# A change to a kernel

A Trainium2 kernel in Tile for eight cores. Each change is traced through the code before it is run; then its result is given, and at the end why.

## The inputs

From the reference program:

~~~python
D_MODEL = 1024
BATCH = 1
SEQ = 1024
DEPTH = 1
HEAD_DIM = 64
POOL_WINDOWS = (2, 4, 8, 16)
POOL_GROUP_DIM = D_MODEL // 16
POOL_DIM = len(POOL_WINDOWS) * POOL_GROUP_DIM
ATTN_GROUPS = ((128, 1), (512, 4), (2048, 16))
N_ATTN_HEADS = (D_MODEL - POOL_DIM) // HEAD_DIM
HEADS_PER_GROUP = N_ATTN_HEADS // len(ATTN_GROUPS)
ATTN_DIM = N_ATTN_HEADS * HEAD_DIM
D_MIX = POOL_DIM + ATTN_DIM
D_IN = POOL_DIM + 3 * ATTN_DIM
D_FF = 64 * int(math.ceil(8 * D_MODEL / (3 * 64)))
RMS_EPS = 1e-6
kernel_name = "hymba_pool_dilated_alibi_macaron"
_drawn_inputs = setup_float32
def setup_float32(seed: int = 0) -> dict:
    key = jax.random.key(0)
    ks = jax.random.split(key, 20)
    f32 = jnp.float32
    def nrm(k, shape, fan_in):
        return jax.random.normal(k, shape, f32) * (fan_in ** -0.5)
    def gain(k, n):
        return 1.0 + 0.02 * jax.random.normal(k, (DEPTH, n), f32)
    return {
        "x": jax.random.normal(ks[0], (BATCH, SEQ, D_MODEL), f32),
        "g_ffn1_pre": gain(ks[1], D_MODEL),
        "w1_gate": nrm(ks[2], (DEPTH, D_MODEL, D_FF), D_MODEL),
        "w1_up": nrm(ks[3], (DEPTH, D_MODEL, D_FF), D_MODEL),
        "w1_down": nrm(ks[4], (DEPTH, D_FF, D_MODEL), D_FF),
        "g_ffn1_post": gain(ks[5], D_MODEL),
        "g_mix_pre": gain(ks[6], D_MODEL),
        "w_in": nrm(ks[7], (DEPTH, D_MODEL, D_IN), D_MODEL),
        "w_pool_lin": nrm(ks[8], (DEPTH, len(POOL_WINDOWS), POOL_GROUP_DIM, POOL_GROUP_DIM), POOL_GROUP_DIM),
        "pool_scale": gain(ks[9], POOL_DIM),
        "w_out": nrm(ks[10], (DEPTH, D_MIX, D_MODEL), D_MIX),
        "g_mix_post": gain(ks[11], D_MODEL),
        "g_ffn2_pre": gain(ks[12], D_MODEL),
        "w2_gate": nrm(ks[13], (DEPTH, D_MODEL, D_FF), D_MODEL),
        "w2_up": nrm(ks[14], (DEPTH, D_MODEL, D_FF), D_MODEL),
        "w2_down": nrm(ks[15], (DEPTH, D_FF, D_MODEL), D_FF),
        "g_ffn2_post": gain(ks[16], D_MODEL),
    }
def setup_float32(seed=0):
    import zlib
    import numpy as np
    out = dict(_drawn_inputs(seed))
    spreads = {}
    factors = {'g_ffn1_pre': 3.802,
     'g_ffn1_post': 5.631,
     'g_mix_pre': 3.698,
     'pool_scale': 12.003,
     'g_mix_post': 11.96,
     'g_ffn2_pre': 20.5,
     'g_ffn2_post': 36.563}
    for name, (base, spread) in spreads.items():
        noise = np.random.default_rng([zlib.crc32(name.encode()), seed]).standard_normal(out[name].shape)
        drawn = base * np.exp(spread * noise) if base else spread * noise
        out[name] = __import__('jax').numpy.asarray(drawn.astype(out[name].dtype))
    for name, factor in factors.items():
        out[name] = (out[name] * factor).astype(out[name].dtype)
    return out
def setup_inputs():
    return {k: jnp.asarray(v).astype(jnp.bfloat16) for k, v in setup_float32(0).items()}
~~~

## The kernel

This version passes the check below. Parts that the changes do not touch are left out, as marked.

~~~python
import numpy as np
import ml_dtypes
from concourse import mybir
import concourse.bass as bass
from concourse.replica_groups import get_cc_xor_peer_info, get_hbm_peer
BF = mybir.dt.bfloat16
F32 = mybir.dt.float32
ALU = mybir.AluOpType
ACT = mybir.ActivationFunctionType
GROUPS = [list(range(8))]
FF = 1376
PIECES = [(0, 256), (256, 640), (640, 1024), (1024, 1376)]
FCH = [(i * 128, min(FF, i * 128 + 128)) for i in range(11)]
NEG = -1e30
WARM0 = 14
FZ = 304
def input_shard_spec():
    return {
        "x": (None, ("core_a", "core_b"), None),
        "w1_gate": (None, None, "hbm"),
        "w1_up": (None, None, "hbm"),
        "w1_down": (None, "hbm", None),
# ... lines 23 to 28 left out
def seg0(b):
    return min(max(2 * b - 1, 0), 12)
def rank_tables():
    bias = np.full((8, 128, 2, 2, 768), NEG, np.float32)
    pool = np.zeros((8, 128, 2, 2, 256), np.float32)
    slopes = [2.0 ** (-8.0 * (i + 1) / 12) for i in range(12)]
    p = np.arange(128)
    for r in range(8):
        jj, sg = r // 4, r % 4
        for jp in range(2):
            j = 2 * jj + jp
            w = 2 ** (j + 1)
            for h in range(2):
                iq = 128 * h + p
                t = 4 * iq + sg
                b = 4 * h + p // 32
                m0 = np.array([seg0(x) for x in b])
                tk = 64 * m0[:, None] + np.arange(256)[None, :]
                d = np.abs(tk - t[:, None])
                bias[r, :, h, jp, 0:256] = np.where(d <= 64, -slopes[j] * d * 8, NEG)
                ik = np.arange(256)[None, :]
                d = np.abs(ik - iq[:, None])
                bias[r, :, h, jp, 256:512] = np.where(d <= 64, -slopes[4 + j] * 4 * d * 8, NEG)
                bias[r, :, h, jp, 512:768] = np.where(d % 4 == 0, -slopes[8 + j] * 4 * d * 8, NEG)
            for i in range(256):
                t = 4 * i + sg
                b = i // 32
                lo = min(max(t - w // 2, 0), 1024)
                hi = min(max(t - w // 2 + w, 0), 1024)
                m0 = seg0(b)
                for tk in range(lo, hi):
                    kk = tk - 64 * m0
                    pool[r, kk % 128, jp, kk // 128, i] += 1.0 / (hi - lo)
                kk = t - 64 * m0
                pool[r, kk % 128, jp, kk // 128, i] -= 1.0
    tab = np.concatenate([bias.reshape(8, 128, 3072), pool.reshape(8, 128, 1024)], axis=2)
    return tab.reshape(1024, 4096).astype(ml_dtypes.bfloat16)
def kernel(tc, ins, outs):
    nc = tc.nc
    out = outs[0][0]
    tab = nc.inline_tensor(rank_tables(), "rank_tab")
    idt = nc.inline_tensor(np.eye(128, dtype=ml_dtypes.bfloat16), "ident")
    V, S, PE, GP = nc.vector, nc.scalar, nc.tensor, nc.gpsimd
    with (
        tc.sbuf_pool(name="wp", bufs=1) as wp,
        tc.sbuf_pool(name="cp", bufs=1) as cp,
        tc.sbuf_pool(name="ap", bufs=2) as ap,
        tc.manual_schedule(),
    ):
        psums = [tc.psum_pool(name="mm", bufs=5), tc.psum_pool(name="aux", bufs=2), tc.psum_pool(name="st", bufs=1)]
        mmp, auxp, stp = [q.__enter__() for q in psums]
        x_in = ins["x"][0]
        xs = cp.tile([128, 2, 1024], BF, name="xs", tag="A")
# ... lines 82 to 85 left out
        ones = cp.tile([128, 512], BF, name="ones")
        V.memset(ones[:], 1.0)
        eps = cp.tile([128, 1], F32, name="eps")
        V.memset(eps[:], 1e-6)
        wl = cp.tile([128, 128], BF, name="wl")
        V.memset(wl[:], 0.0)
        g0b = cp.tile([128, 1024], BF, name="g0b", tag="act")
        ident = cp.tile([128, 128], BF, name="ident")
        nc.sync.dma_start(out=ident[:], in_=idt[:, :])
        nc.sync.dma_start(out=g0b[:], in_=ins["g_ffn1_pre"][0:1, :].to_broadcast([128, 1024]))
        pid = nc.sync.partition_id()
        def warm(dst, n, k):
            for _ in range(k):
                PE.matmul(dst, ones[:, 0:128], ones[:, 0:n], start=True, stop=True)
        wt = auxp.tile([128, 512], F32, name="wt", tag="aux")
        warm(wt[:], 512, WARM0)
        tick = cp.tile([1, 64], BF, name="tick")
        ticks = [0]
        hist = []
        def load(dst, src, lag=None):
            if lag and len(hist) % 2 == 0:
                pace(hist[-lag])
            nc.sync.dma_start(out=dst, in_=src)
            hist.append(dst[0:1, 0, 0:1] if len(dst.shape) == 3 else dst[0:1, 0:1])
        def pace(ap_):
            n = ticks[0]
            ticks[0] += 1
            nc.sync.dma_start(out=tick[0:1, n : n + 1], in_=ap_)
        gall = cp.tile([41, 128], BF, name="gall")
        def load_gu(pre, n, lst, lag=None, gate=False):
            a, b = PIECES[n]
            for key in ("gate", "up"):
                t = wp.tile([128, 8, b - a], BF, name=f"{pre}{key}{n}", tag=f"{key}{n}")
                src = ins[f"{pre}_{key}"][0].rearrange("(c p) f -> p c f", p=128)
                if gate:
                    GP.tensor_copy(t[0:1, 0, 0:2], mr[0:1, 0, 0, 0:2])
                    gate = False
                for c0 in (0, 4):
                    load(t[:, c0 : c0 + 4, :], src[:, c0 : c0 + 4, a:b], lag)
                lst[key].append(t)
        def load_down(pre, lst, lag=None):
            for f, (a, b) in enumerate(FCH):
                t = wp.tile([128, 1024], BF, name=f"{pre}down{f}", tag=f"down{f}")
                lst["down"].append(t)
                load(t[0 : b - a, :], ins[f"{pre}_down"][0][a:b, :], lag)
        w1 = {"gate": [], "up": [], "down": []}
        w2 = {"gate": [], "up": [], "down": []}
        for n in range(4):
            load_gu("w1", n, w1)
            if n == 1:
                for q, k in enumerate(["g_ffn1_post", "g_mix_pre", "g_mix_post", "g_ffn2_pre", "g_ffn2_post"]):
                    nc.sync.dma_start(out=gall[8 * q : 8 * q + 8, :], in_=ins[k][0].rearrange("(c p) -> c p", p=128))
                nc.sync.dma_start(out=gall[40:41, :], in_=ins["pool_scale"][:, :])
        load_down("w1", w1)
        wz = []
        for n in range(5):
            t = wp.tile([128, 8, 512], BF, name=f"wz{n}", tag=f"wz{n}")
            wz.append(t)
            src = ins["w_in"][0].rearrange("(c p) f -> p c f", p=128)
            lag = 4 if n >= 2 else None
            if n < 4:
                for c0 in (0, 2, 4, 6):
# ... lines 148 to 152 left out
        rt = cp.tile([128, 4096], BF, name="rt")
# ... lines 154 to 158 left out
        def load_wo(a, b):
            for k in range(a, b):
                t = wp.tile([128, 1024], BF, name=f"wo{k}", tag=f"down{k}")
                if k == 4:
                    GP.tensor_copy(t[0:1, 0:2], zrq[0:1, 0, 1, 0:2])
                load(t[:], ins["w_out"][0][128 * k : 128 * k + 128, :], 4)
                wo.append(t)
        load_wo(0, 4)
        p1 = cp.tile([128, 2, 8, 64], BF, name="p1", tag="p")
        r1 = cp.tile([128, 2, 8, 64], BF, name="r1")
        zrq = cp.tile([128, 8, 2, 144], BF, name="zrq")
        zrv = cp.tile([128, 8, 2, 160], BF, name="zrv")
        ms = cp.tile([128, 8, 4, 32], BF, name="ms")
        mr = cp.tile([128, 8, 4, 32], BF, name="mr")
        h2s = cp.tile([128, 2, 8, 64], BF, name="h2s")
        h2r = cp.tile([128, 2, 8, 64], BF, name="h2r")
        def piece_of(f):
            a, b = FCH[f]
            pi = next(i for i, (pa, pb) in enumerate(PIECES) if pa <= a < pb)
            return pi, a - PIECES[pi][0], b - a
        def gate_up256(w, hT, dst):
            def mms(pg, f, es, which=(0, 1)):
                pi, o, m = piece_of(f)
                rhs = hT[:, es, :, :, :].rearrange("p e u c t -> p (e u) c t")
                for k in which:
                    wt_ = (w["gate"], w["up"])[k]
                    lo = 256 * k + 128 * es.start
                    for c in range(8):
                        PE.matmul(pg[0:m, lo : lo + 128 * (es.stop - es.start)], wt_[pi][:, c, o : o + m], rhs[:, :, c, :], start=(c == 0), stop=(c == 7))
            def evac(pg, f):
                m = piece_of(f)[2]
                sg = ap.tile([128, 256], BF, name="sg", bufs=3)
                S.activation(sg[0:m, :], pg[0:m, 0:256], ACT.Silu)
                V.tensor_tensor(dst[0:m, f].rearrange("p a b -> p (a b)"), sg[0:m, :], pg[0:m, 256:512], ALU.mult)
            pgs = [mmp.tile([128, 512], F32, name="pg", tag="mm") for _ in range(2)]
            for k in range(2):
                for f in range(2):
                    mms(pgs[f], f, slice(0, 1), (k,))
            for f in range(2):
                mms(pgs[f], f, slice(1, 2))
                evac(pgs[f], f)
            for f in range(2, 11):
                pg = mmp.tile([128, 512], F32, name="pg", tag="mm")
                mms(pg, f, slice(0, 2))
                evac(pg, f)
        FG = [(0, 4), (4, 8), (8, 10), (10, 11)]
        def gu_mm(w, rhs, grp):
            pg = mmp.tile([128, 512], F32, name="pg", tag="mm")
            for n, f in enumerate(range(*grp)):
                pi, o, m = piece_of(f)
                for q, wt in ((0, w["gate"]), (1, w["up"])):
                    lo = 256 * q + 64 * n
                    for c in range(8):
                        PE.matmul(pg[0:m, lo : lo + 64], wt[pi][:, c, o : o + m], rhs[:, c, :], start=(c == 0), stop=(c == 7))
            return pg
        def gu_ev(pg, grp, dst, e, u, r=None):
            k = grp[1] - grp[0]
            m = piece_of(grp[0])[2]
            v = pg[0:m, :].rearrange("p (q f t) -> p q f t", q=2, f=4)[:, :, 0:k, :]
            if r is not None:
                t = ap.tile([128, 2, 4, 64], BF, name="gut")
                V.tensor_tensor(t[0:m, :, 0:k], v, r[0:m].unsqueeze(1).unsqueeze(1).to_broadcast([m, 2, k, 64]), ALU.mult)
                v = t[0:m, :, 0:k, :]
            sg = ap.tile([128, 256], BF, name="sg", bufs=3)
            sgv = sg[0:m, :].rearrange("p (f t) -> p f t", f=4)[:, 0:k, :]
            S.activation(sgv, v[:, 0], ACT.Silu)
            V.tensor_tensor(dst[0:m, grp[0] : grp[1], e, 64 * u : 64 * u + 64], sgv, v[:, 1], ALU.mult)
        def down(w, act, e, lo, n, between=None):
            pt = mmp.tile([128, 512], F32, name="pt", tag="mm")
            for c in range(8):
                if between and c in between:
                    between[c]()
                for f, (a, b) in enumerate(FCH):
                    PE.matmul(
                        pt[:, c * n : (c + 1) * n],
                        w["down"][f][0 : b - a, 128 * c : 128 * c + 128],
                        act[0 : b - a, f, e, lo : lo + n],
                        start=(f == 0),
                        stop=(f == 10),
                    )
            return pt[:, 0 : 8 * n].rearrange("p (c t) -> p c t", c=8)
        HV = (slice(0, 4), slice(4, 8))
        def square(y, sq=None, hv=slice(0, 8)):
            if sq is None:
                sq = ap.tile([128, 8, y.shape[2]], BF, name=f"sq{y.shape[2]}", tag="sq")
            S.activation(sq[:, hv], y[:, hv], ACT.Square)
            return sq
        def rstd(sq, tag):
            n = sq.shape[2]
            pst = stp.tile([128, 64], F32, name="pst", tag="st")
            for c in range(8):
                PE.matmul(pst[:, 0:n], ones[:, 0:128], sq[:, c, :], start=(c == 0), stop=(c == 7))
            l = ap.tile([128, n], F32, name=f"lnv{n}", tag="lnv")
            S.activation(l[:], pst[:, 0:n], ACT.Ln, scale=1.0 / 1024, bias=eps[:])
            r = ap.tile([128, n], BF, name=f"rr{n}{tag}", tag="rr" + tag)
            S.activation(r[:], l[:], ACT.Exp, scale=-0.5)
            return r
        def bc(r, k=8):
            return r[:].unsqueeze(1).to_broadcast([128, k, r.shape[1]])
        def gained(y, gain, name):
            n = y.shape[2]
            t = ap.tile([128, 8, n], BF, name=f"{name}{n}", tag=name)
            V.tensor_tensor(t[:], y, gain[:, :, 0:n], ALU.mult)
            return t
        def residual(yg, r, res, dst):
            V.tensor_tensor(yg[:], yg[:], bc(r), ALU.mult)
            V.tensor_tensor(dst, yg[:], res, ALU.add)
        with tc.collective(replica_groups=GROUPS, shared_outs=[r1[:], zrq[:], zrv[:], mr[:], h2r[:]], sems=9) as cc:
            sems = list(cc.sems)
            def pair_send(dst, src):
                sem = sems.pop(0)
                for arm in tc.SwitchCoreId([mybir.EngineType.Pool], n=128):
                    pr = get_hbm_peer(arm.pa)
                    cc.remote_dma(dst, src, remote_sem=sem, pid=pr.peer_pid, routing_id=pr.peer_routing_id, dma_engine_mask=pr.peer_dma_mask)
                cc.wait_inc(sem, 16, acquire=[dst])
            def bcast(dst, src, **kw):
                sem = sems.pop(0)
                inc = cc.remote_dma_broadcast_einops(dst, src, remote_sem=sem, **kw)
                cc.wait_inc(sem, inc, acquire=[dst])
            hT = cp.tile([128, 2, 2, 8, 64], BF, name="hT", tag="C")
            xT = cp.tile([128, 2, 8, 64], BF, name="xT")
            rs = cp.tile([128, 2], F32, name="rs")
            ss = cp.tile([128, 2], F32, name="ss")
            hs = cp.tile([128, 2, 1024], BF, name="hs", tag="B")
            sqs = cp.tile([128, 1024], BF, name="sqs", tag="vtu")
            def transposed(src, dst, cp_):
                tp = auxp.tile([128, 1024], BF, name="tp", tag="aux")
                for c in range(8):
                    PE.transpose(tp[:, 128 * c : 128 * c + 128], src[:, 128 * c : 128 * c + 128], ident[:])
                for u in range(2):
                    cp_(
                        dst(u).rearrange("p c (s i) -> p c s i", s=4),
                        tp[:].rearrange("p (c u i s) -> p u c s i", c=8, u=2, s=4)[:, u],
                    )
# ... lines 293 to 298 left out
            V.tensor_scalar(hs[:, 0, :], hs[:, 0, :], rs[:, 0:1], None, ALU.mult)
            V.tensor_tensor(hs[:, 1, :], xs[:, 1, :], g0b[:], ALU.mult)
            V.tensor_scalar(hs[:, 1, :], hs[:, 1, :], rs[:, 1:2], None, ALU.mult)
            for e in range(2):
                transposed(hs[:, e, :], lambda u: hT[:, e, u], (S.copy, V.tensor_copy)[e])
            S.preload_act_table_set("silu_and_others")
            act1 = cp.tile([128, 11, 2, 128], BF, name="act1", tag="act")
            gate_up256(w1, hT, act1)
            S.preload_act_table_set("natural_log_exp_and_others")
            gs = cp.tile([128, 41], F32, name="gs")
            gp = auxp.tile([128, 1024], BF, name="gp", tag="aux")
            PE.transpose(gp[:, 0:41], gall[0:41, :], ident[0:41, 0:41])
            V.tensor_copy(gs[:], gp[:, 0:41])
            G = [None]
            for n in range(5):
                t = cp.tile([128, 8, 64], BF, name=f"G{n}")
                (V if n < 2 else GP).tensor_scalar(t[:], gs[:, 8 * n : 8 * n + 8].unsqueeze(2).to_broadcast([128, 8, 64]), 0.5 if n in (0, 4) else 1.0, None, ALU.mult)
                G.append(t)
            transposed(xs[:, 0, :], lambda u: xT[:, u], V.tensor_copy)
            def send_partner(w, act, u, ps, rs_):
                pt = down(w, act, 1, 64 * u, 64)
                S.copy(ps[:, u], pt)
                pair_send(rs_[:, u], ps[:, u])
            def own_sum(w, act, lo, n, rs_, between=None):
                pt = down(w, act, 0, lo, n, between)
                y = ap.tile([128, 8, n], BF, name=f"y{n}", tag="y")
                sq = None
                o = lo % 64
                for hv in HV:
                    V.tensor_tensor(y[:, hv], pt[:, hv], rs_[:, lo // 64, hv, o : o + n], ALU.add)
                    sq = square(y, sq, hv)
                return y, sq
            x1 = cp.tile([128, 2, 8, 64], BF, name="x1")
            zq = cp.tile([128, 2, 8, 144], BF, name="zq", tag="A")
            zv = cp.tile([128, 2, 8, 160], BF, name="zv", tag="act")
            QK = [(256, 0), (512, 1), (768, 2), (1024, 5), (1280, 3), (1536, 4)]
            VU = [(1792, 3), (2048, 0), (2304, 1), (0, 2)]
            uv = cp.tile([128, 2, 8, 2, 64], BF, name="uv", tag="B")
            cl5 = cp.tile([128, 5, 8, 2, 16], BF, name="cl5")
            def chunk(dst, col, xg):
                col = (col - 256) % 2560
                for c in range(8):
                    PE.matmul(dst, wz[col // 512][:, c, col % 512 : col % 512 + 128], xg[:, c, :], start=(c == 0), stop=(c == 7))
            def qk_mm(xg, between):
                pts = [mmp.tile([128, 512], F32, name="pq", tag="mm") for _ in range(2)]
# ... lines 344 to 349 left out
            def vu_mm(xg, items, pt=None):
                if pt is None:
                    pt = auxp.tile([128, 512], F32, name="pvu", tag="aux")
                for col, n in items:
                    for jj in range(2):
                        chunk(pt[:, 256 * jj + 64 * n : 256 * jj + 64 * n + 64], col + 128 * jj, xg)
                return pt
            def spread(dst, src, r, nc_, nf, copy=True):
                V.tensor_tensor(
                    dst[:, :, 0 : 16 * nc_].rearrange("p s (n i) -> p s n i", n=nc_),
# ... lines 360 to 372 left out
            def qk_ev(u, pts, r):
                for jj in range(2):
                    spread(zq[:, u, 4 * jj : 4 * jj + 4, :], pts[jj], r, 5, 1)
                bcast(zrq[:, :, u, :], zq[:, u], rearrange="R p S f -> S p R f")
            def vu_ev(u, pt, r):
                for jj in range(2):
                    spread(zv[:, u, 4 * jj : 4 * jj + 4, :], pt[:, 256 * jj : 256 * jj + 256], r, 2, 2, copy=False)
                v = zv[:, u].rearrange("p (j s) f -> p j s f", j=2)[:, :, :, 32:160]
                V.tensor_copy(v[:, :, 1:4], v[:, :, 0:1].to_broadcast([128, 2, 3, 128]))
                bcast(zrv[:, :, u, :], zv[:, u], rearrange="R p S f -> S p R f")
            def q_stage(u):
                V.tensor_copy(cl5[:, 0:3, :, u, :], zrq[:, :, u, 0:48].rearrange("p r (n i) -> p n r i", n=3))
            def v_stage(u):
                GP.tensor_copy(uv[:, 0, :, u, :], zrv[:, :, u, 32:96])
                GP.tensor_copy(cl5[:, 3:5, :, u, :], zrv[:, :, u, 0:32].rearrange("p r (n i) -> p n r i", n=2))
            send_partner(w1, act1, 0, p1, r1)
            y0, sq0 = own_sum(w1, act1, 0, 64, r1)
            yg0 = gained(y0[:], G[1], "yg")
            send_partner(w1, act1, 1, p1, r1)
            ra0 = rstd(sq0, "a")
            residual(yg0, ra0, xT[:, 0], x1[:, 0])
            xg0 = gained(x1[:, 0], G[2], "xg")
            sqb0 = square(x1[:, 0])
# ... lines 396 to 398 left out
            hold = []
            def chain_1a():
                ra1 = rstd(sq1, "a")
                residual(yg1, ra1, xT[:, 1], x1[:, 1])
                hold.append(gained(x1[:, 1], G[2], "xg"))
                hold.append(square(x1[:, 1]))
            def chain_1b():
                hold.append(rstd(hold[1], "c"))
# ... lines 407 to 422 left out
            def v_stage2(u):
                V.tensor_copy(uv[:, 1, :, u, :], zrv[:, :, u, 96:160])
            KO = [80, 48, 64]
# ... lines 426 to 431 left out
            vt = cp.tile([128, nv + 4, 128], BF, name="vt", tag="C")
            ut = cp.tile([128, nv, 128], BF, name="ut", tag="vtu")
# ... lines 434 to 437 left out
            def scores(h, jp, fill=0):
                sl = slice(64 * jp, 64 * jp + 64)
                ps = scp.tile([128, 1024], F32, name="ps", tag="ps")
                warm(ps[:, 768:1024], 256, fill)
                for bb in range(4):
                    b = 4 * h + bb
                    PE.matmul(ps[32 * bb : 32 * bb + 32, 0:256], clf[sl, 0, 32 * b : 32 * b + 32], zseg[sl, seg0(b) : seg0(b) + 4, KO[0] : KO[0] + 64], start=True, stop=True)
                PE.matmul(ps[:, 256:512], clf[sl, 1, 128 * h : 128 * h + 128], zseg[sl, :, KO[1] : KO[1] + 16], start=True, stop=True)
                PE.matmul(ps[:, 512:768], clf[sl, 2, 128 * h : 128 * h + 128], zseg[sl, :, KO[2] : KO[2] + 16], start=True, stop=True)
                sb = ap.tile([128, 768], F32, name="sb")
                mx = ap.tile([128, 1], F32, name="mx")
                o = (h * 2 + jp) * 768
                V.tensor_tensor_reduce(sb[:], ps[:, 0:768], rt[:, o : o + 768], -0.125, 3e38, ALU.add, ALU.min, mx[:])
                return sb, mx
            def expo(sm):
                sb, mx = sm
                pb = ap.tile([128, 768], BF, name="pb")
                den = ap.tile([128, 1], F32, name="den")
                S.activation(pb[:], sb[:], ACT.Exp, scale=-1.0, bias=mx[:], accum_out=den[:])
                return pb, den
            def normalize(pd):
                pb, den = pd
                rd = ap.tile([128, 1], F32, name="rd")
                V.reciprocal(rd[:], den[:])
                V.tensor_scalar(pb[:], pb[:], rd[:], None, ALU.mult)
            def p_transposed(pd, cp_):
                pb, _ = pd
                pp = tap.tile([128, 1024], BF, name="pp", tag="ta")
                for k in range(6):
                    PE.transpose(pp[:, 128 * k : 128 * k + 128], pb[:, 128 * k : 128 * k + 128], ident[:])
                pT = ap.tile([128, 6, 128], BF, name="pT", bufs=4)
                cp_(pT[:], pp[:, 0:768].rearrange("p (k q) -> p k q", k=6))
                return pT
            def lin_u(part, cp_):
                ms_ = m0s[4 * part : 4 * part + 4]
                pu = tap.tile([128, 512], F32, name="pu", tag="ta")
# ... lines 474 to 476 left out
            VS = [uvf[:, 1, 64 * m : 64 * m + 128] for m in m0s] + [clf[:, 3 + g, 128 * k : 128 * k + 128] for g in range(2) for k in range(2)]
            def values(a, b, cp_):
                pv = tap.tile([128, 1024], BF, name="pv", tag="ta")
                for q in range(a, b):
                    PE.transpose(pv[:, 128 * (q - a) : 128 * (q - a) + 128], VS[q], ident[:])
                cp_(vt[:, a:b, :], pv[:, 0 : 128 * (b - a)].rearrange("p (n d) -> p n d", d=128))
            def mixed(h, PT):
                if h == 0:
                    po = pop.tile([128, 4, 128], F32, name="po", tag="po")
                else:
                    po = scp.tile([128, 1024], F32, name="po2", tag="ps")[:, 0:512].rearrange("p (a b) -> p a b", a=4)
# ... lines 488 to 495 left out
                for jp in range(2):
                    sl = slice(64 * jp, 64 * jp + 64)
                    for bb in range(4):
                        b = 4 * h + bb
                        for k in range(2):
                            vi = vidx[seg0(b) + 2 * k]
                            PE.matmul(po[sl, 1, 32 * bb : 32 * bb + 32], vt[:, vi, sl], PT[jp][:, k, 32 * bb : 32 * bb + 32], start=(k == 0), stop=(k == 1))
                    for g in range(2):
                        for k in range(2):
                            PE.matmul(po[sl, 2 + g, :], vt[:, nv + 2 * g + k, sl], PT[jp][:, 2 + 2 * g + k, :], start=(k == 0), stop=(k == 1))
                S.activation(ms[:, 4 * h : 4 * h + 4, 0, :], po[:, 0, :].rearrange("p (r i) -> p r i", r=4), ACT.Copy, scale=gs[:, 40:41])
                V.tensor_copy(ms[:, 4 * h : 4 * h + 4, 1:4, :], po[:, 1:4, :].rearrange("p n (r i) -> p r n i", r=4))
            a00 = scores(0, 0, 3)
            a01 = scores(0, 1)
# ... lines 510 to 512 left out
            normalize(a00)
            a01 = expo(a01)
            a10 = scores(1, 0)
            t00 = p_transposed(a00, S.copy)
            normalize(a01)
            v_stage2(0)
# ... lines 519 to 539 left out
            psums = [tc.psum_pool(name="mm2", bufs=5), tc.psum_pool(name="aux2", bufs=2), tc.psum_pool(name="st2", bufs=1)]
            mmp, auxp, stp = [q.__enter__() for q in psums]
            x2 = cp.tile([128, 2, 8, 64], BF, name="x2")
            act2 = cp.tile([128, 11, 2, 128], BF, name="act2", tag="act")
            def w_out(u, between=None):
                def rhs_of(n, jj):
                    v = mr[:, 4 * jj : 4 * jj + 4, n, 16 * u : 16 * u + 16]
                    return v if u == 0 else v.rearrange("p s (v i) -> p v s i", v=2)
                sq = ap.tile([128, 8, 64], BF, name="sqo", tag="sq")
                yg = ap.tile([128, 8, 64], BF, name="ygo", tag="yg")
                pts = []
                for half in range(2):
                    if half and between:
                        between()
                    pt = mmp.tile([128, 512], F32, name="pt", tag="mm")
                    pts.append(pt[:, 0:256].rearrange("p (c t) -> p c t", c=4))
                    for c in range(4 * half, 4 * half + 4):
                        for k in range(8):
                            n, jj = k // 2, k % 2
                            PE.matmul(pt[:, 64 * (c % 4) : 64 * (c % 4) + 64], wo[k][:, 128 * c : 128 * c + 128], rhs_of(n, jj), start=(k == 0), stop=(k == 7))
                    S.activation(sq[:, HV[half]], pts[half], ACT.Square)
                def gains():
                    for half in range(2):
                        V.tensor_tensor(yg[:, HV[half]], pts[half], G[3][:, HV[half]], ALU.mult)
                return sq, yg, gains
            wt = mmp.tile([128, 512], F32, name="wt", tag="mm")
            warm(wt[:], 512, 5)
            sq0, yg0, gn0 = w_out(0)
            gn0()
            hold = []
            def chain_a0():
                ra0 = rstd(sq0, "a")
                residual(yg0, ra0, x1[:, 0], x2[:, 0])
                hold.append(gained(x2[:, 0], G[4], "xg"))
            sq1, yg1, gn1 = w_out(1, chain_a0)
            wt = mmp.tile([128, 512], F32, name="wt", tag="mm")
            warm(wt[:], 512, 4)
            hold.append(square(x2[:, 0]))
            xg0, sqb0 = hold
            gn1()
            rb0 = rstd(sqb0, "b")
            ra1 = rstd(sq1, "a")
            V.tensor_tensor(h2s[:, 0], xg0[:], bc(rb0), ALU.mult)
            pair_send(h2r[:, 0], h2s[:, 0])
            V.tensor_tensor(yg1[:], yg1[:], bc(ra1), ALU.mult)
            for v in range(2):
                V.tensor_tensor(
                    x2[:, 1, :, 32 * v : 32 * v + 32].rearrange("p c (s i) -> p c s i", s=4),
                    yg1[:, :, 32 * v : 32 * v + 32].rearrange("p c (s i) -> p c s i", s=4),
                    x1[:, 1].rearrange("p c (s v i) -> p v c s i", s=4, v=2)[:, v],
                    ALU.add,
                )
            xg1 = gained(x2[:, 1], G[4], "xg")
            sqb1 = square(x2[:, 1])
            pgs = [gu_mm(w2, xg0, FG[0])]
            rb1 = rstd(sqb1, "c")
            V.tensor_tensor(h2s[:, 1], xg1[:], bc(rb1), ALU.mult)
            S.preload_act_table_set("silu_and_others")
            for n, grp in enumerate(FG):
                if n:
                    pgs.append(gu_mm(w2, xg0, grp))
                gu_ev(pgs[n], grp, act2, 0, 0, rb0)
            pair_send(h2r[:, 1], h2s[:, 1])
        fs = cp.tile([64, 3, 1024], BF, name="fs", tag="B")
        p2 = cp.tile([128, 2, 8, 64], BF, name="p2", tag="p")
        r2 = cp.tile([128, 2, 8, 64], BF, name="r2")
        ev = [[wp.tile([128, 8, 512], BF, name=f"ev{u}{k}", tag=f"wz{2 * u + k}") for k in range(2)] for u in range(2)]
        for u in range(2):
            for k in range(2):
                GP.memset(ev[u][k][0:64], 0.0)
        evs = [[ev[u][k][0:64].rearrange("p a b -> p (a b)").rearrange("p (r d) -> p r d", r=4) for k in range(2)] for u in range(2)]
        load_down("w2", w2, 5)
        with tc.collective(replica_groups=GROUPS, shared_outs=[r2[:]] + [e_[0:64] for ee in ev for e_ in ee], sems=5) as cc:
            sems = list(cc.sems)
            PARTS = [(0, 64), (64, 32), (96, 32)]
            def gather0(q, src):
                lo, n = PARTS[q]
                u, p0 = lo // 64, lo % 64
                sem = sems.pop(0)
                dst = [evs[u][k][p0 : p0 + n] for k in range(2)]
                for arm in tc.SwitchCoreId([mybir.EngineType.Pool], n=128):
                    r = arm.logical % 8
                    if r == 0:
                        inc = sum(get_cc_xor_peer_info(arm.logical + z, z, node_id_4=arm.node_id_4).peer_dma_mask.bit_count() for z in range(1, 8))
                        cc.wait_inc(sem, inc, acquire=[ev[u][0][p0 : p0 + n], ev[u][1][p0 : p0 + n]])
                    else:
                        to = get_cc_xor_peer_info(arm.logical, r, node_id_4=arm.node_id_4)
                        cc.remote_dma(
                            dst[r // 4][:, r % 4, :], src, remote_sem=sem, pid=to.peer_pid, routing_id=to.peer_routing_id,
                            dma_engine_mask=to.peer_dma_mask,
                        )
                ov = out.rearrange("(r p) d -> p r d", p=128)[lo : lo + n]
                nc.sync.dma_start(out=ov[:, 0, :], in_=src)
                nc.sync.dma_start(out=ov[:, 1:4, :], in_=dst[0][:, 1:4, :])
                nc.sync.dma_start(out=ov[:, 4:8, :], in_=dst[1])
            def finish_out(q, yg, r):
                lo, n = PARTS[q]
                u, o = lo // 64, lo % 64
                x3 = ap.tile([128, 8, n], BF, name=f"x3n{n}", tag="x3n")
                def halves():
                    for hv in HV:
                        V.tensor_tensor(yg[:, hv], yg[:, hv], bc(r, 4), ALU.mult)
                        V.tensor_tensor(
                            x3[:, hv].rearrange("p c (i s) -> p c s i", s=4),
                            yg[:, hv].rearrange("p c (s i) -> p c s i", s=4),
                            x2[:, u, hv, o : o + n].rearrange("p c (s i) -> p c s i", s=4),
                            ALU.add,
                        )
                def trans():
                    for half, cp_ in ((0, S.copy), (1, V.tensor_copy)):
                        tp = auxp.tile([128, 1024], BF, name="tp", tag="aux")
                        for c in range(4):
                            PE.transpose(tp[0:n, 128 * c : 128 * c + 128], x3[:, 4 * half + c, :], ident[:])
                        cp_(fs[0:n, q, 512 * half : 512 * half + 512], tp[0:n, 0:512])
                    gather0(q, fs[0:n, q, :])
                return halves, trans
            for grp in FG:
                gu_ev(gu_mm(w2, h2r[:, 0], grp), grp, act2, 1, 0)
            S.preload_act_table_set("natural_log_exp_and_others")
            send_partner(w2, act2, 0, p2, r2)
            y0, sq0 = own_sum(w2, act2, 0, 64, r2)
            yg0 = gained(y0[:], G[5], "yg")
            pgs = [gu_mm(w2, h2s[:, 1], FG[0])]
            ra0 = rstd(sq0, "a")
            S.preload_act_table_set("silu_and_others")
            halves0, trans0 = finish_out(0, yg0, ra0)
            halves0()
            for n, grp in enumerate(FG):
                if n:
                    pgs.append(gu_mm(w2, h2s[:, 1], grp))
                gu_ev(pgs[n], grp, act2, 0, 1)
                if n == 1:
                    trans0()
            for grp in FG:
                gu_ev(gu_mm(w2, h2r[:, 1], grp), grp, act2, 1, 1)
            S.preload_act_table_set("natural_log_exp_and_others")
            send_partner(w2, act2, 1, p2, r2)
            y1, sq1 = own_sum(w2, act2, 64, 32, r2)
            yg1 = gained(y1[:], G[5], "yg")
            hold = []
            def chain_1a():
                ra1 = rstd(sq1, "a")
                halves1, trans1 = finish_out(1, yg1, ra1)
                halves1()
                hold.append(trans1)
            y2, sq2 = own_sum(w2, act2, 96, 32, r2, {4: chain_1a})
            yg2 = gained(y2[:], G[5], "yg")
            hold[0]()
            ra2 = rstd(sq2, "a")
            wt = mmp.tile([128, 512], F32, name="wt", tag="mm")
            warm(wt[:], 512, 3)
            halves2, trans2 = finish_out(2, yg2, ra2)
            halves2()
            trans2()
# ... lines 694 to 696 left out
~~~

## The check

Each version is built for the chip and then run in the instruction-level simulator with its race detector on. The run must end, and the outputs must be finite and agree with the reference within bounds. A version can fail by a data race, a semaphore race, a deadlock, NaN or inf, wrong values, a read of memory that it has not written, or a refusal by the build. The simulator fills memory that was never written with NaN and refuses most reads of bytes that still belong to an earlier tile. Tile gives a tile its slot at its first write; tiles of one tag take their slots in the order in which the code first writes them, while other ready work may be reordered; a deadlock over slots is found when the kernel is built.

## Change 1, to the kernel above

~~~diff
--- before.py
+++ after.py
@@ -68,6 +68,8 @@
     out = outs[0][0]
     tab = nc.inline_tensor(rank_tables(), "rank_tab")
     idt = nc.inline_tensor(np.eye(128, dtype=ml_dtypes.bfloat16), "ident")
+    sel_np = np.concatenate([np.tile(np.eye(t), (128 // t, 128 // t)) for t in (64, 32)], axis=1)
+    selt = nc.inline_tensor(sel_np.astype(np.float32), "sel_tab")
     V, S, PE, GP = nc.vector, nc.scalar, nc.tensor, nc.gpsimd
     with (
         tc.sbuf_pool(name="wp", bufs=1) as wp,
@@ -111,7 +113,7 @@
             n = ticks[0]
             ticks[0] += 1
             nc.sync.dma_start(out=tick[0:1, n : n + 1], in_=ap_)
-        gall = cp.tile([41, 128], BF, name="gall")
+        gall = cp.tile([33, 128], BF, name="gall")
         def load_gu(pre, n, lst, lag=None, gate=False):
             a, b = PIECES[n]
             for key in ("gate", "up"):
@@ -133,9 +135,9 @@
         for n in range(4):
             load_gu("w1", n, w1)
             if n == 1:
-                for q, k in enumerate(["g_ffn1_post", "g_mix_pre", "g_mix_post", "g_ffn2_pre", "g_ffn2_post"]):
+                for q, k in enumerate(["g_ffn1_post", "g_mix_pre", "g_mix_post", "g_ffn2_pre"]):
                     nc.sync.dma_start(out=gall[8 * q : 8 * q + 8, :], in_=ins[k][0].rearrange("(c p) -> c p", p=128))
-                nc.sync.dma_start(out=gall[40:41, :], in_=ins["pool_scale"][:, :])
+                nc.sync.dma_start(out=gall[32:33, :], in_=ins["pool_scale"][:, :])
         load_down("w1", w1)
         wz = []
         for n in range(5):
@@ -164,6 +166,13 @@
                 load(t[:], ins["w_out"][0][128 * k : 128 * k + 128, :], 4)
                 wo.append(t)
         load_wo(0, 4)
+        sel = cp.tile([128, 2, 128], F32, name="sel")
+        nc.sync.dma_start(out=sel[:], in_=selt[:, :].rearrange("p (a b) -> p a b", a=2))
+        gt = cp.tile([128, 768], BF, name="gt")
+        for T, w0 in ((64, 0), (32, 512)):
+            W = 8 * T
+            for q in range(128 // T):
+                nc.sync.dma_start(out=gt[T * q : T * q + T, w0 : w0 + W], in_=ins["g_ffn2_post"][0:1, W * q : W * q + W].to_broadcast([T, W]))
         p1 = cp.tile([128, 2, 8, 64], BF, name="p1", tag="p")
         r1 = cp.tile([128, 2, 8, 64], BF, name="r1")
         zrq = cp.tile([128, 8, 2, 144], BF, name="zrq")
@@ -202,9 +211,11 @@
                 mms(pg, f, slice(0, 2))
                 evac(pg, f)
         FG = [(0, 4), (4, 8), (8, 10), (10, 11)]
-        def gu_mm(w, rhs, grp):
+        def gu_mm(w, rhs, grp, mid=None):
             pg = mmp.tile([128, 512], F32, name="pg", tag="mm")
             for n, f in enumerate(range(*grp)):
+                if mid and n == 1:
+                    mid()
                 pi, o, m = piece_of(f)
                 for q, wt in ((0, w["gate"]), (1, w["up"])):
                     lo = 256 * q + 64 * n
@@ -305,14 +316,14 @@
             act1 = cp.tile([128, 11, 2, 128], BF, name="act1", tag="act")
             gate_up256(w1, hT, act1)
             S.preload_act_table_set("natural_log_exp_and_others")
-            gs = cp.tile([128, 41], F32, name="gs")
+            gs = cp.tile([128, 33], F32, name="gs")
             gp = auxp.tile([128, 1024], BF, name="gp", tag="aux")
-            PE.transpose(gp[:, 0:41], gall[0:41, :], ident[0:41, 0:41])
-            V.tensor_copy(gs[:], gp[:, 0:41])
+            PE.transpose(gp[:, 0:33], gall[0:33, :], ident[0:33, 0:33])
+            V.tensor_copy(gs[:], gp[:, 0:33])
             G = [None]
-            for n in range(5):
+            for n in range(4):
                 t = cp.tile([128, 8, 64], BF, name=f"G{n}")
-                (V if n < 2 else GP).tensor_scalar(t[:], gs[:, 8 * n : 8 * n + 8].unsqueeze(2).to_broadcast([128, 8, 64]), 0.5 if n in (0, 4) else 1.0, None, ALU.mult)
+                (V if n < 2 else GP).tensor_scalar(t[:], gs[:, 8 * n : 8 * n + 8].unsqueeze(2).to_broadcast([128, 8, 64]), 0.5 if n == 0 else 1.0, None, ALU.mult)
                 G.append(t)
             transposed(xs[:, 0, :], lambda u: xT[:, u], V.tensor_copy)
             def send_partner(w, act, u, ps, rs_):
@@ -382,6 +393,9 @@
                 bcast(zrv[:, :, u, :], zv[:, u], rearrange="R p S f -> S p R f")
             def q_stage(u):
                 V.tensor_copy(cl5[:, 0:3, :, u, :], zrq[:, :, u, 0:48].rearrange("p r (n i) -> p n r i", n=3))
+            x1n = cp.tile([128, 2, 8, 64], BF, name="x1n")
+            def x1_natural(u):
+                GP.tensor_copy(x1n[:, u].rearrange("p c (i s) -> p c i s", s=4), x1[:, u].rearrange("p c (s i) -> p c i s", s=4))
             def v_stage(u):
                 GP.tensor_copy(uv[:, 0, :, u, :], zrv[:, :, u, 32:96])
                 GP.tensor_copy(cl5[:, 3:5, :, u, :], zrv[:, :, u, 0:32].rearrange("p r (n i) -> p n r i", n=2))
@@ -503,13 +517,15 @@
                     for g in range(2):
                         for k in range(2):
                             PE.matmul(po[sl, 2 + g, :], vt[:, nv + 2 * g + k, sl], PT[jp][:, 2 + 2 * g + k, :], start=(k == 0), stop=(k == 1))
-                S.activation(ms[:, 4 * h : 4 * h + 4, 0, :], po[:, 0, :].rearrange("p (r i) -> p r i", r=4), ACT.Copy, scale=gs[:, 40:41])
+                S.activation(ms[:, 4 * h : 4 * h + 4, 0, :], po[:, 0, :].rearrange("p (r i) -> p r i", r=4), ACT.Copy, scale=gs[:, 32:33])
                 V.tensor_copy(ms[:, 4 * h : 4 * h + 4, 1:4, :], po[:, 1:4, :].rearrange("p n (r i) -> p r n i", r=4))
             a00 = scores(0, 0, 3)
             a01 = scores(0, 1)
             a00 = expo(a00)
             v_stage(0)
             v_stage(1)
+            x1_natural(0)
+            x1_natural(1)
             normalize(a00)
             a01 = expo(a01)
             a10 = scores(1, 0)
@@ -543,8 +559,7 @@
             act2 = cp.tile([128, 11, 2, 128], BF, name="act2", tag="act")
             def w_out(u, between=None):
                 def rhs_of(n, jj):
-                    v = mr[:, 4 * jj : 4 * jj + 4, n, 16 * u : 16 * u + 16]
-                    return v if u == 0 else v.rearrange("p s (v i) -> p v s i", v=2)
+                    return mr[:, 4 * jj : 4 * jj + 4, n, 16 * u : 16 * u + 16].rearrange("p s i -> p i s")
                 sq = ap.tile([128, 8, 64], BF, name="sqo", tag="sq")
                 yg = ap.tile([128, 8, 64], BF, name="ygo", tag="yg")
                 pts = []
@@ -569,7 +584,7 @@
             hold = []
             def chain_a0():
                 ra0 = rstd(sq0, "a")
-                residual(yg0, ra0, x1[:, 0], x2[:, 0])
+                residual(yg0, ra0, x1n[:, 0], x2[:, 0])
                 hold.append(gained(x2[:, 0], G[4], "xg"))
             sq1, yg1, gn1 = w_out(1, chain_a0)
             wt = mmp.tile([128, 512], F32, name="wt", tag="mm")
@@ -582,13 +597,7 @@
             V.tensor_tensor(h2s[:, 0], xg0[:], bc(rb0), ALU.mult)
             pair_send(h2r[:, 0], h2s[:, 0])
             V.tensor_tensor(yg1[:], yg1[:], bc(ra1), ALU.mult)
-            for v in range(2):
-                V.tensor_tensor(
-                    x2[:, 1, :, 32 * v : 32 * v + 32].rearrange("p c (s i) -> p c s i", s=4),
-                    yg1[:, :, 32 * v : 32 * v + 32].rearrange("p c (s i) -> p c s i", s=4),
-                    x1[:, 1].rearrange("p c (s v i) -> p v c s i", s=4, v=2)[:, v],
-                    ALU.add,
-                )
+            V.tensor_tensor(x2[:, 1], yg1[:], x1n[:, 1], ALU.add)
             xg1 = gained(x2[:, 1], G[4], "xg")
             sqb1 = square(x2[:, 1])
             pgs = [gu_mm(w2, xg0, FG[0])]
@@ -600,96 +609,118 @@
                     pgs.append(gu_mm(w2, xg0, grp))
                 gu_ev(pgs[n], grp, act2, 0, 0, rb0)
             pair_send(h2r[:, 1], h2s[:, 1])
-        fs = cp.tile([64, 3, 1024], BF, name="fs", tag="B")
-        p2 = cp.tile([128, 2, 8, 64], BF, name="p2", tag="p")
-        r2 = cp.tile([128, 2, 8, 64], BF, name="r2")
-        ev = [[wp.tile([128, 8, 512], BF, name=f"ev{u}{k}", tag=f"wz{2 * u + k}") for k in range(2)] for u in range(2)]
-        for u in range(2):
-            for k in range(2):
-                GP.memset(ev[u][k][0:64], 0.0)
-        evs = [[ev[u][k][0:64].rearrange("p a b -> p (a b)").rearrange("p (r d) -> p r d", r=4) for k in range(2)] for u in range(2)]
+        p2 = cp.tile([128, 2, 512], BF, name="p2", tag="p")
+        r2 = cp.tile([128, 2, 512], BF, name="r2")
+        xr = cp.tile([128, 2, 512], BF, name="xr", tag="B")
+        PARTS = [(0, 64, 0), (64, 32, 0), (96, 32, 256)]
+        fs = [cp.tile([128, 8 * n], BF, name=f"fs{q}") for q, (lo, n, o) in enumerate(PARTS)]
+        ev = [wp.tile([128, 8, 512], BF, name=f"ev{q}", tag=f"wz{q}") for q in range(3)]
+        GP.tensor_scalar(gt[:], gt[:], 0.5, None, ALU.mult)
+        for q, (lo, n, o) in enumerate(PARTS):
+            GP.memset(ev[q][:, :, 0 : 8 * n], 0.0)
         load_down("w2", w2, 5)
-        with tc.collective(replica_groups=GROUPS, shared_outs=[r2[:]] + [e_[0:64] for ee in ev for e_ in ee], sems=5) as cc:
+        def tok_down(pt, e, lo, T, stop, mid=None):
+            W = 8 * T
+            for f, (a, b) in enumerate(FCH):
+                if mid and f == 4:
+                    mid()
+                for q in range(128 // T):
+                    PE.matmul(
+                        pt[T * q : T * q + T, 0:W],
+                        act2[0 : b - a, f, e, lo : lo + T],
+                        w2["down"][f][0 : b - a, W * q : W * q + W],
+                        start=(f == 0),
+                        stop=(stop and f == 10),
+                    )
+        def own_part(q, mid=None):
+            lo, T, _ = PARTS[q]
+            pt = mmp.tile([128, 512], F32, name="pt", tag="mm")
+            tok_down(pt, 0, lo, T, False, mid)
+            return pt
+        def partner_part(u):
+            pt = mmp.tile([128, 512], F32, name="pt", tag="mm")
+            for lo, T, o in PARTS[:1] if u == 0 else PARTS[1:]:
+                tok_down(pt[:, o : o + 8 * T], 1, lo, T, True)
+            S.copy(p2[:, u], pt[:])
+        def res_tokens(q):
+            lo, T, o = PARTS[q]
+            C = T // 16
+            tp = auxp.tile([128, 1024], BF, name="tp", tag="aux")
+            for c in range(8):
+                k = c // C
+                PE.transpose(
+                    tp[T * k : T * k + T, 128 * (c % C) : 128 * (c % C) + 128], x2[:, lo // 64, c, lo % 64 : lo % 64 + T], ident[:]
+                )
+            V.tensor_copy(xr[:, lo // 64, o : o + 8 * T], tp[:, 0 : 8 * T])
+        with tc.collective(replica_groups=GROUPS, shared_outs=[r2[:]] + [e_[:] for e_ in ev], sems=5) as cc:
             sems = list(cc.sems)
-            PARTS = [(0, 64), (64, 32), (96, 32)]
-            def gather0(q, src):
-                lo, n = PARTS[q]
-                u, p0 = lo // 64, lo % 64
+            def gather0(q):
+                lo, T, _ = PARTS[q]
+                W = 8 * T
                 sem = sems.pop(0)
-                dst = [evs[u][k][p0 : p0 + n] for k in range(2)]
                 for arm in tc.SwitchCoreId([mybir.EngineType.Pool], n=128):
                     r = arm.logical % 8
                     if r == 0:
                         inc = sum(get_cc_xor_peer_info(arm.logical + z, z, node_id_4=arm.node_id_4).peer_dma_mask.bit_count() for z in range(1, 8))
-                        cc.wait_inc(sem, inc, acquire=[ev[u][0][p0 : p0 + n], ev[u][1][p0 : p0 + n]])
+                        cc.wait_inc(sem, inc, acquire=[ev[q][:]])
                     else:
                         to = get_cc_xor_peer_info(arm.logical, r, node_id_4=arm.node_id_4)
                         cc.remote_dma(
-                            dst[r // 4][:, r % 4, :], src, remote_sem=sem, pid=to.peer_pid, routing_id=to.peer_routing_id,
+                            ev[q][:, r, 0:W], fs[q][:], remote_sem=sem, pid=to.peer_pid, routing_id=to.peer_routing_id,
                             dma_engine_mask=to.peer_dma_mask,
                         )
-                ov = out.rearrange("(r p) d -> p r d", p=128)[lo : lo + n]
-                nc.sync.dma_start(out=ov[:, 0, :], in_=src)
-                nc.sync.dma_start(out=ov[:, 1:4, :], in_=dst[0][:, 1:4, :])
-                nc.sync.dma_start(out=ov[:, 4:8, :], in_=dst[1])
-            def finish_out(q, yg, r):
-                lo, n = PARTS[q]
-                u, o = lo // 64, lo % 64
-                x3 = ap.tile([128, 8, n], BF, name=f"x3n{n}", tag="x3n")
-                def halves():
-                    for hv in HV:
-                        V.tensor_tensor(yg[:, hv], yg[:, hv], bc(r, 4), ALU.mult)
-                        V.tensor_tensor(
-                            x3[:, hv].rearrange("p c (i s) -> p c s i", s=4),
-                            yg[:, hv].rearrange("p c (s i) -> p c s i", s=4),
-                            x2[:, u, hv, o : o + n].rearrange("p c (s i) -> p c s i", s=4),
-                            ALU.add,
-                        )
-                def trans():
-                    for half, cp_ in ((0, S.copy), (1, V.tensor_copy)):
-                        tp = auxp.tile([128, 1024], BF, name="tp", tag="aux")
-                        for c in range(4):
-                            PE.transpose(tp[0:n, 128 * c : 128 * c + 128], x3[:, 4 * half + c, :], ident[:])
-                        cp_(fs[0:n, q, 512 * half : 512 * half + 512], tp[0:n, 0:512])
-                    gather0(q, fs[0:n, q, :])
-                return halves, trans
-            for grp in FG:
+                ov = out.rearrange("(r p) d -> p r d", p=128)[lo : lo + T]
+                for k in range(128 // T):
+                    nc.sync.dma_start(out=ov[:, 0, W * k : W * k + W], in_=fs[q][T * k : T * k + T, :])
+                for k in range(128 // T):
+                    nc.sync.dma_start(out=ov[:, 1:8, W * k : W * k + W], in_=ev[q][T * k : T * k + T, 1:8, 0:W])
+            def chain(q, pt):
+                lo, T, o = PARTS[q]
+                W, u, h = 8 * T, lo // 64, (0 if T == 64 else 1)
+                PE.matmul(pt[:, 0:W], ident[:], r2[:, u, o : o + W], start=False, stop=True)
+                sj = ap.tile([128, 512], BF, name="sj", tag="sq")
+                ssq = ap.tile([128, 1], F32, name="ssq")
+                S.activation(sj[:, 0:W], pt[:, 0:W], ACT.Square, accum_out=ssq[:])
+                yg = ap.tile([128, 512], BF, name="ygt", tag="yg")
+                V.tensor_tensor(yg[:, 0:W], pt[:, 0:W], gt[:, 512 * h : 512 * h + W], ALU.mult)
+                def rest():
+                    pst = stp.tile([128, 64], F32, name="pst", tag="st")
+                    PE.matmul(pst[:, 0:1], sel[:, h, :], ssq[:], start=True, stop=True)
+                    l = ap.tile([128, 1], F32, name="lt")
+                    S.activation(l[:], pst[:, 0:1], ACT.Ln, scale=1.0 / 1024, bias=eps[:])
+                    r = ap.tile([128, 1], F32, name="rt1")
+                    S.activation(r[:], l[:], ACT.Exp, scale=-0.5)
+                    V.scalar_tensor_tensor(fs[q][:], yg[:, 0:W], r[:], xr[:, u, o : o + W], ALU.mult, ALU.add)
+                    gather0(q)
+                return rest
+            for n, grp in enumerate(FG):
                 gu_ev(gu_mm(w2, h2r[:, 0], grp), grp, act2, 1, 0)
+                if n < 3:
+                    res_tokens(n)
             S.preload_act_table_set("natural_log_exp_and_others")
-            send_partner(w2, act2, 0, p2, r2)
-            y0, sq0 = own_sum(w2, act2, 0, 64, r2)
-            yg0 = gained(y0[:], G[5], "yg")
-            pgs = [gu_mm(w2, h2s[:, 1], FG[0])]
-            ra0 = rstd(sq0, "a")
+            partner_part(0)
+            pair_send(r2[:, 0], p2[:, 0])
+            pt0 = own_part(0)
+            pgs = [gu_mm(w2, h2r[:, 1], FG[0])]
+            rest0 = chain(0, pt0)
+            pgs.append(gu_mm(w2, h2r[:, 1], FG[1], rest0))
             S.preload_act_table_set("silu_and_others")
-            halves0, trans0 = finish_out(0, yg0, ra0)
-            halves0()
             for n, grp in enumerate(FG):
-                if n:
-                    pgs.append(gu_mm(w2, h2s[:, 1], grp))
-                gu_ev(pgs[n], grp, act2, 0, 1)
-                if n == 1:
-                    trans0()
-            for grp in FG:
-                gu_ev(gu_mm(w2, h2r[:, 1], grp), grp, act2, 1, 1)
+                if n > 1:
+                    pgs.append(gu_mm(w2, h2r[:, 1], grp))
+                gu_ev(pgs[n], grp, act2, 1, 1)
+            for n, grp in enumerate(FG):
+                gu_ev(gu_mm(w2, h2s[:, 1], grp), grp, act2, 0, 1)
+                if n == 0:
+                    partner_part(1)
+                    pair_send(r2[:, 1], p2[:, 1])
             S.preload_act_table_set("natural_log_exp_and_others")
-            send_partner(w2, act2, 1, p2, r2)
-            y1, sq1 = own_sum(w2, act2, 64, 32, r2)
-            yg1 = gained(y1[:], G[5], "yg")
-            hold = []
-            def chain_1a():
-                ra1 = rstd(sq1, "a")
-                halves1, trans1 = finish_out(1, yg1, ra1)
-                halves1()
-                hold.append(trans1)
-            y2, sq2 = own_sum(w2, act2, 96, 32, r2, {4: chain_1a})
-            yg2 = gained(y2[:], G[5], "yg")
-            hold[0]()
-            ra2 = rstd(sq2, "a")
+            pt1 = own_part(1)
+            rest1 = chain(1, pt1)
+            pt2 = own_part(2, rest1)
+            rest2 = chain(2, pt2)
             wt = mmp.tile([128, 512], F32, name="wt", tag="mm")
-            warm(wt[:], 512, 3)
-            halves2, trans2 = finish_out(2, yg2, ra2)
-            halves2()
-            trans2()
+            warm(wt[:], 512, 2)
+            rest2()
         for q in reversed(psums):
             q.__exit__(None, None, None)
~~~

### Trace

**Step 1. Hunks in order.**
- `sel_tab`: inline float32 [128,256].
- `gall` goes from 41 to 33 rows: `g_ffn2_post` leaves, and `pool_scale` moves to row 32.
- `sel` (1024 B) and `gt` (1536 B) are new SBUF tiles filled by sync DMAs.
- `gu_mm` gains a `mid` callback.
- `gs` and `gp` narrow to 33 columns; the G loop drops G[5].
- `x1n` (2048 B) and `x1_natural` run on Pool.
- The scale becomes `gs[:, 32:33]`.
- `w_out`: rhs order `p i s`; residuals read `x1n`.
- The tail puts tokens on partitions: `tok_down`, `own_part`, `partner_part`, `res_tokens`, `chain`, new `fs`, `ev` (tags wz0..2), `xr` (tag B), p2 and r2 as [128,2,512], five semaphores.

**Step 2. Gains.** Rows 8q..8q+7 for q=0..3 fill 0..31, and row 32 is `pool_scale`; all 33 rows are written before the transpose. G[1..4] read columns 0..31. The only 0.5 left is n==0; the dropped n==4 factor reappears in `GP.tensor_scalar(gt[:], gt[:], 0.5, ...)`. The transpose has an odd count, 33, so the Trainium skill's PSUM page implies that column 33 of `gp` becomes zero; only 0:33 is copied.

**Step 3. Is `gt` fully written, with the right gains?** T=64: q=0,1 write partitions 64q..64q+63, columns 0:512, gains 512q onward. T=32: q=0..3 write partitions 32q..32q+31, columns 512:768, gains 256q onward. All 128×768 elements are covered, with partition T*q+t holding model columns W*q..W*q+W-1. The sync queue may wait at `load_wo(0, 4)` for the w1 down tiles, but PE needs neither `gt` nor `sel` there.

**Step 4. Token order.** `mr[:, 4jj:4jj+4, n, 16u:16u+16]` as `p i s` gives column 4*i+s, local token 64u+4i+s. `x1` holds s*16+i. `x1_natural` pairs `(i s) -> i s` with `(s i) -> i s`, shapes [128,8,16,4] on both sides. Does u=1 still need its v split? Natural order puts local tokens 64..95 in columns 0..31, which PARTS[1] and PARTS[2] slice as lo%64 = 0 and 32. Every reader (`h2s`, act2, `res_tokens`) follows the order of x2, and the partner uses it too. `x1_natural(0)` and `(1)` are issued after both halves of x1 and before `w_out`. Pool touches only SBUF here.

**Step 5. `tok_down` accumulation bits.** For T=64, f=0: start=True on partitions 0..63, then on 64..127, columns 0:512; f=5 adds; f=10 has 96 contraction rows from partition 0. Could the second start erase the first partial sum? It clears quadrants 2 and 3 only, whereas the first group lives in 0 and 1. For T=32 each q owns one quadrant. The weight slice ends at W*q+W = 1024 in both forms. M is 64 at partitions 0/64, or 32 at 0/32/64/96: legal column tiles, and all row tiles start at 0.

`partner_part(1)` places PARTS[1] in columns 0:256 and PARTS[2] in 256:512 of one bank. The second part's start clears bits of the first, but the first has completed f=10 and only bits are cleared. `S.copy(p2[:, u], pt[:])` reads 512 written columns.

**Step 6. The `chain` matmul.** `PE.matmul(pt[:, 0:W], ident[:], r2[:, u, o:o+W], start=False, stop=True)` comes after `own_part`, which set the bits in all four quadrants of columns 0:W. No other matmul uses that bank in between: `pgs`, `pst` and `tp` are other tiles. It therefore adds the partner's sum. r2 is protected by `cc.wait_inc(sem, 16, acquire=[dst])`. Square on ScalarE and the multiply on VectorE read the same bank; Tile orders two engines on one bank.

**Step 7. Statistics.** Partition T*k+t holds a partial sum over W columns. `sel[:, h, :]` is ones where p≡m mod T; it is symmetric, so the product gives every partition the sum for its token. h=0 takes eye(64) tiles, h=1 eye(32). Operands are F32 both, `pst[:, 0:1]` is F32 PSUM. Scale 1/1024 plus eps, Ln, then Exp(-0.5). Sums stay F32.

**Step 8. `res_tokens`.** T=64: C=4, k=c//4, columns 128*(c%4). c=0 goes to partitions 0..63, column 0; c=7 to 64..127, column 384. T=32: C=2, c=7 goes to partitions 96..127, column 128. All 8T columns are filled. BF output matches BF input; unit step and an even count keep the paired writes aligned. `xr` columns 0:512 for u=0, and 0:256 and 256:512 for u=1, are written before each chain. The three calls at n=0..2 precede the chains.

**Step 9. `ev`.** Non-zero cores do not wait, but their sync DMAs read `ev[q][..., 1:8, 0:W]`. Is that initialized? `GP.memset(ev[q][:, :, 0 : 8 * n], 0.0)` covers 0:W, as 8*n = W. Columns 256:512 of ev1 and ev2 stay unwritten, and no DMA names them; they appear only in `shared_outs` and `acquire`, where r2 also appears before any write. The memset claims the wz slot. Remote destination [128,W] equals source `fs[q][:]`. Output rows lo..lo+T-1 and columns W*k match the layout.

**Step 10. Semaphores and order.** Pops: r2[0], gather 0, r2[1], gather 1, gather 2: five of five, in the same order on all cores. Core 0's Pool waits in gather 0 before pair_send 1; the other cores' sends for gather 0 need only r2[0], already exchanged. act2 with e=1,u=1 is complete before `partner_part(1)`; e=0,u=1 before `own_part(1)`. FG[1] has n==1, so `rest0` does run, and its Ln/Exp precede the silu preload. At most a few of five mm slots are live.

**Step 11. Removed waits and space.** `finish_out` and its `own_sum` calls leave; their r2 reads are replaced by the chain matmul behind the same acquire. Growth is 6656 B (`sel`, `gt`, `x1n`, `fs`) less 5120 B (G, tag B from 6144 to 4096, x3n), about 1.5 KiB plus small columns. The total cannot be formed with lines left out. The reused tags yg and sq keep 1024 B.

**Step 12. Operands.** `V.scalar_tensor_tensor(fs[q][:], yg, r, xr, mult, add)` has two SBUF inputs starting at partition 0 and an F32 [128,1] scalar. It computes yg*r plus the residual.

**Step 13. Weighing.** No fault was found. The riskiest access is the start=False add into a bank filled by quadrant groups, closed by the f==0 starts having set bits over all columns and quadrants. Next is the part-written `ev`, closed by the memset width. What remains is space and builder acceptance. The forecast is a pass.

Verdict before the run: it passes the check (chance of passing: 77 in 100).

### Result

The version passed the check.

## Why change 1 passed

A near version deadlocked:

~~~text
concourse.bass_interp.DeadlockException: Deadlock detected!
Tile wo0_240 (needed by I-241, InstDMACopy from kernel.py::110) is waiting for a slot of tag 'down0' of pool 'wp' (bufs=1); all of that tag's slots are held by w1down0_178.
If the tiles on a line above must be live at the same time, raise bufs= for their tag or give some of them another tag.
Core 0, ins I-243, InstDMACopy from kernel.py::115 deadlocked waiting for instruction I-241, InstDMACopy from kernel.py::110 to start in instruction I-243
Core 0, ins I-244, InstDMACopy from kernel.py::110 deadlocked waiting for instruction I-243, InstDMACopy from kernel.py::115 to start in instruction I-244
[cut]
~~~

From that version to this one:

~~~diff
--- before.py
+++ after.py
@@ -326,5 +326,4 @@
                 (V if n < 2 else GP).tensor_scalar(t[:], gs[:, 8 * n : 8 * n + 8].unsqueeze(2).to_broadcast([128, 8, 64]), 0.5 if n == 0 else 1.0, None, ALU.mult)
                 G.append(t)
-            GP.tensor_scalar(gt[:], gt[:], 0.5, None, ALU.mult)
             transposed(xs[:, 0, :], lambda u: xT[:, u], V.tensor_copy)
             def send_partner(w, act, u, ps, rs_):
@@ -617,4 +616,5 @@
         fs = [cp.tile([128, 8 * n], BF, name=f"fs{q}") for q, (lo, n, o) in enumerate(PARTS)]
         ev = [wp.tile([128, 8, 512], BF, name=f"ev{q}", tag=f"wz{q}") for q in range(3)]
+        GP.tensor_scalar(gt[:], gt[:], 0.5, None, ALU.mult)
         for q, (lo, n, o) in enumerate(PARTS):
             GP.memset(ev[q][:, :, 0 : 8 * n], 0.0)
~~~

The fragile place is the Pool instruction that halves `gt`. `gt` is filled by sync DMAs issued after `load_wo(0, 4)`. The first of those loads needs slot `down0`, held until every matmul reading `w1down0` has finished.

The near version put `GP.tensor_scalar(gt[:], gt[:], 0.5, ...)` before `transposed(xs[:, 0, :], ...)`, ahead of the first `pair_send` on Pool. Under `tc.manual_schedule()` each queue runs in the written order, so Pool stood at that multiply, waiting for `gt` behind the blocked sync queue. The message prints the sync side: `wo0_240` waits for the slot held by `w1down0_178`, and I-243 and I-244 queue behind I-241. The rest is cut. The likely closing link is that `own_sum` needs `r1` from a partner's send, `rstd(sq0, "a")` on PE needs that sum, and the remaining FFN1 down matmuls follow it. So the slot is never freed.

Here the multiply stands after the first collective's code, beside `GP.memset(ev[q]...)`, behind both FFN1 sends. Pool can issue them, `w1down0` is released, the `wo` and `gt` loads run, and only `chain` reads the scaled `gt`. The order comes from the code and the wait for slot `down0` from the message; the rest of the cycle, through Pool's sends, is read from the code, because that part of the message is cut.

Simulator result; the chip was not run.

The trace in hindsight. No step traced the risk that the near version exposes. Step 3 came closest: it saw the sync queue wait at `load_wo(0, 4)` but cleared only PE, and never placed Pool's `gt` multiply against the sends. Steps 5 to 9 close the accumulation, layout and memset questions correctly.

Step 10 is false in "Core 0's Pool waits in gather 0 before pair_send 1": `cc.wait_inc` there has no `block_collective=True`, so it executes nothing and holds no engine; later accesses to `ev[q]` wait.

Step 4's order of `x1` before `x1_natural` rests partly on left-out lines, because the call of `chain_1a` is not printed. The pass settles the space and builder-acceptance doubts of steps 11 and 13, for the build and simulator only.

To carry over. When a new Pool instruction reads a tile loaded by a sync DMA queued behind a load that waits for a reused slot, check whether freeing that slot needs a send issued later on Pool. If it does, and `tc.manual_schedule()` keeps the written order, the instruction cannot stand before that send: place it after the send, or issue the tile's DMA ahead of that load.
